# A change to a kernel

A Trainium2 kernel in raw Bass. Each change is traced through the code before it is run; then its result is given, and at the end why.

## The inputs

From the reference program:

~~~python
D_MODEL = 1024
BATCH = 1
SEQ = 128
DEPTH = 2
DEC_BATCH = 1
DEC_SEQ = 512
PAST_LEN = 128
GRID_W = 64
EPS = 1e-6
N_MOD = 6
SSD_HEADDIM = 64
SSD_HEADS = D_MODEL // SSD_HEADDIM
SSD_INNER = SSD_HEADS * SSD_HEADDIM
SSD_GROUPS = 2
SSD_STATE = 128
SSD_CONV_W = 3
SSD_CHUNK = 128
SSD_XBC = SSD_INNER + 2 * SSD_GROUPS * SSD_STATE
SC_WIDTH = D_MODEL
SC_CONV_W = 3
MIX0_IN = SSD_INNER + SSD_XBC + 2 * SSD_HEADS + 3 * SC_WIDTH
MIX0_OUT = SSD_INNER + SC_WIDTH
NA_HEAD_DIM = 64
NA_HEADS = D_MODEL // NA_HEAD_DIM
NA_INNER = NA_HEADS * NA_HEAD_DIM
NA_KH = 8
NA_KW = 16
Q_BLOCK = 128
D_FF = ((8 * D_MODEL // 3 + 255) // 256) * 256
FFN_CONV_W = 3
N_SSD_LAYERS = (DEPTH + 1) // 2
N_NA_LAYERS = DEPTH // 2
kernel_name = 'hybrid_ssd_conv_natten_prefix_dit_step'
~~~

## The kernel

This version passes the check below. Parts that the changes do not touch are left out, as marked.

~~~python
from contextlib import ExitStack, contextmanager
import concourse.bass as bass
from concourse import mybir
F32 = mybir.dt.float32
F32R = mybir.dt.float32r
I32 = mybir.dt.int32
ALU = mybir.AluOpType
ACT = mybir.ActivationFunctionType
P = 128
D = 1024
C = D // P
NCTX, NLAT = 128, 512
PAD = 4
LAT0 = NCTX + PAD
T = LAT0 + NLAT
HALF = T // 2
NB0 = HALF - LAT0
HEADS, HD, NS = 16, 64, 128
GROUPS = 2
LC = NLAT // P
NC = LC + 1
EPS = 1e-6
GRID_W = 64
ROWS = NLAT // GRID_W
QW, SPAN = 16, 32
QB = GRID_W // QW
DR, DC = 15, 31
TABW = 64
BIG = 1e30
MIX_STEPS = 10
FF = 2816
FC = FF // P
FA = 12
FB = FC - FA
KINDS = 5
K_DA, K_SUM, K_DT, K_END, K_DEC = range(KINDS)
RAW, RING = 2, 4
# ... lines 38 to 40 left out
OWN = 3
UNITS = 2 * NC
# ... lines 43 to 49 left out
QKV_SLOTS = 3 * C
# ... lines 51 to 54 left out
FFN_SLOTS = 2 * FC + 2 * 2 * C
SLOT_FFN = [SLOT_OUT + OUT_SLOTS, SLOT_OUT + OUT_SLOTS + FFN_SLOTS + QKV_SLOTS + NA_SLOTS]
SLOT_QKV = SLOT_FFN[0] + FFN_SLOTS
SLOT_NA = SLOT_QKV + QKV_SLOTS
ALL_SLOTS = SLOT_FFN[1] + FFN_SLOTS
TILE_MIX = IN_SLOTS
TILE_OUT = TILE_MIX + MIX_SLOTS
FFN_TILES = 2 * FC + 2 * C
TILE_FFN = [TILE_OUT + C, TILE_OUT + C + FFN_TILES + QKV_SLOTS + C]
TILE_QKV = TILE_FFN[0] + FFN_TILES
TILE_NA = TILE_QKV + QKV_SLOTS
# ... lines 66 to 71 left out
XBC = 12
WIN = [32, 24, 8, 0]
BTYPE = [0, 1, 1, 2]
# ... lines 75 to 78 left out
    def did(self, ins):
        ins.then_inc(self.sem, 1)
        self.n += 1
    def wait(self):
        self.eng.wait_ge(self.sem, self.base + self.n)
    def then_wait(self, ins):
        self.did(ins)
        self.wait()
    @contextmanager
    def loop(self, count, per):
        start = self.base + self.n
        with self.eng.Fori(0, count) as i:
            self.base, self.n = start + i * per, 0
            yield i
            assert self.n == per, f"steps per iteration: {self.n}"
        self.base, self.n = start + count * per, 0
def trunk(nc, x_prompt, x_sample, state_ssd, cache_k, cache_v, c, c_ctx, ada_w, ada_b, norm_mix_g, norm_ffn_g,
# ... lines 96 to 100 left out
    with ExitStack() as ctx:
        def sb(name, shape, dt=F32):
            return ctx.enter_context(nc.sbuf_tensor(name, shape, dt))
        def sem(name):
            return ctx.enter_context(nc.semaphore(name))
# ... lines 106 to 110 left out
        act_hi = sb("act_hi", [P, C * T], F32R)
        outs_at = -(-nc.sbuf_base // 32) * 32
        act_lo = sb("act_lo", [P, C * T], F32R)
        assert nc.sbuf_base == outs_at + C * T * 4, (nc.sbuf_base, outs_at)
        ident = sb("ident", [P, P])
# ... lines 116 to 123 left out
        wb = nc.alloc_sbuf_tensor_at("wb", [P, 2, 2], F32, offset=tri_at + 384)
# ... lines 125 to 139 left out
        def at(name, off, shape, dt=F32):
            n = 4
            for s in shape[1:]:
                n *= s
            assert off + n <= arena_bytes, (name, off + n, arena_bytes)
            return nc.alloc_sbuf_tensor_at(name, shape, dt, offset=at_base + off)
        CT = C * T * 4
        X0 = 2 * CT + 4 * T * 4
# ... lines 148 to 178 left out
        def mix(name, shape, dt=F32):
# ... lines 180 to 209 left out
        fg = [at("fg0", FA * T * 4, [P, T + 2]), at("fg1", FA * T * 4 + ROW, [P, T + 2])]
        ft = [at("ft0", FA * T * 4 + 2 * ROW, [P, T]), at("ft1", FA * T * 4 + 3 * ROW, [P, T])]
        fe = [at("fe0", FA * T * 4 + 4 * ROW, [P, T]), at("fe1", FA * T * 4 + 5 * ROW, [P, T])]
        fa = [at("fa0", FA * T * 4 + 6 * ROW, [P, T]), at("fa1", AFTER + FA * T * 4, [P, T])]
        TQ = NLAT + NCTX
# ... lines 215 to 244 stand in the diff
        S = {n: sem(n) for n in (
            "raw_loaded0 raw_loaded1 high_split low_split slot_used tile_free0 tile_free1 params_loaded "
            "tokens_loaded table_loaded table_stored consts_ready table_ready dskip_loaded par_transposed "
            "par_ready first_loaded0 first_loaded1 first_loaded2 first_loaded3 first_loaded4 first_loaded5 "
            "first_loaded6 first_loaded7 dtrow_ready ya_ready csil_ready x_transposed x_scaled x_copied ada_loaded "
            "ada_used row_copied mod_turned first_summed first_copied first_turned nt_ready dskip_ready mod_ready "
            "squares_ready squares_used squares_summed roots_ready token_inverse rinv_spread scaled_ready rinv_ready pool_scaled act_high "
            "act_ready x_spilled x_reloaded wdt_loaded wdt_ready dt_summed sc_ready sums_ready group_summed "
# ... lines 253 to 261 stand in the diff
        PIECES = [(0, 0, NCTX, 0, 1), (0, LAT0, HALF, LAT0, 0), (1, 0, HALF, HALF, 0)]
        STREAMS = [(0, NCTX, 1), (LAT0, T, 0)]
# ... lines 264 to 269 stand in the diff
        def rows(dram, k0, k1, col):
            return dram.rearrange("(k p) n -> p k n", p=P)[:, k0:k1, bass.ds(col, P)]
        w_in, w_out = ssd_w_in[0], mix0_w_out[0]
        w_qkv, w_no = na_w_qkv[0], na_w_out[0]
        FPARTS = [(0, FA), (FA, FB)]
        @block.sync
        def _(sp):
            def weights(b, i, s, src, nk=C):
                if not (isinstance(i, int) and b + 4 * i + s < RAW):
                    sp.wait_ge(S["low_split"], b + s - RAW + 1 + 4 * i)
                dst = raw[:, s % RAW, 0:nk * P].rearrange("p (k n) -> p k n", k=nk)
                sp.dma_start(dst, src).then_inc(S[f"raw_loaded{s % RAW}"], 16)
            def params(tile_row, src):
                t, r = tile_row // P, tile_row % P
                n = src.shape[0]
                sp.dma_start(prow[r:r + n, t, :], src).then_inc(S["params_loaded"], 16)
# ... lines 286 to 319 left out
            def ada_load(step, q, lay, sec):
# ... lines 321 to 323 left out
                src = bass.AP(tensor=ada_w.tensor, offset=sec * D + (lay * D + 2 * q * P) * wide, ap=[[wide, P], [P * wide, 2], [1, D]])
# ... lines 325 to 342 left out
            for lay, j0, j1, sec0 in ((0, 0, MODS - 2, 2), (1, MODS - 2, C - 1, 2 - MODS)):
                if j0 == 0:
                    mix_loads(0, 0, 2, lambda s: mix_weights(1, s))
                with sp.Fori(max(j0, 1), j1) as j:
                    src = state_of(j)
# ... lines 348 to 353 left out
            for i in range(C // 2):
                for q in range(2):
                    step = 2 * i + q
# ... lines 357 to 379 left out
            sp.dma_start(x_dram, x[:]).then_inc(S["x_spilled"], 16)
# ... lines 381 to 383 left out
            def window_load(hh, windows):
                for r in range(ROWS):
                    sp.dma_start(win[QW * r:QW * r + QW, hh], windows[r]).then_inc(S[f"win_loaded{hh}"], 16)
# ... lines 387 to 390 left out
            sp.wait_ge(S["act_ready"], 4 * C)
            sp.wait_ge(S["squares_summed"], 4)
            sp.wait_ge(S["x_spilled"], 32)
            sp.wait_ge(S["table_stored"], 16)
            sp.dma_start(kc[:], cache_k[0, 0].rearrange("s h d -> s (h d)")).then_inc(S["caches_loaded"], 16)
            sp.dma_start(vc[:], cache_v[0, 0].rearrange("s h d -> s (h d)")).then_inc(S["caches_loaded"], 16)
# ... lines 397 to 400 left out
            with sp.Fori(0, 2) as i:
                qkv_weights(2, i)
            for s in range(4):
                weights(SLOT_NA, 0, s, rows(w_no, 0, C, s * P))
            with sp.Fori(0, C - 1) as i:
                for hh in range(2):
# ... lines 407 to 413 stand in the diff
                weights(SLOT_NA + 4, 0, s, rows(w_no, 0, C, (4 + s) * P))
            ffn_loads(1)
            for q, n in enumerate(OUT_DVE):
                sp.wait_ge(S["out_scaled"], q + 1)
                dst = y_sample[0, n * P:n * P + P, :] if n < LC else y_prompt[0]
                sp.dma_start(dst, outs[:, n, :]).then_inc(S["stored"], 16)
        @block.gpsimd
        def _(pool):
# ... lines 422 to 429 left out
            st.wait()
            g.affine_select(out=ident[:], in_=ident[:], compare_op=ALU.not_equal, fill=1.0, base=0, pattern=[[-1, P]], channel_multiplier=1)
            for n, (op, sign) in enumerate(((ALU.is_ge, 1), (ALU.is_ge, -1), (ALU.is_gt, 1), (ALU.is_gt, -1))):
                last = g.affine_select(out=tri[:, n, :], in_=tri[:, n, :], compare_op=op, fill=0.0, base=0,
                                       pattern=[[sign, P]], channel_multiplier=-sign)
            last.then_inc(S["consts_ready"], 1)
            g.iota(qi[:, 0:1], pattern=[[0, 1]], base=0, channel_multiplier=1)
            g.iota(qi[:, 1:1 + SPAN], pattern=[[1, SPAN]], base=0, channel_multiplier=0).then_inc(S["consts_ready"], 1)
            def low(b, i, s):
                pool.wait_ge(S["high_split"], b + s + 1 + 4 * i)
                g.tensor_tensor(w_lo[:, s], raw[:, s % RAW], w_hi[:, s], ALU.subtract).then_inc(S["low_split"], 1)
# ... lines 441 to 447 left out
            with pool.Fori(0, (SLOT_QKV - SLOT_FFN[0]) // 4) as i:
                for s in range(4):
                    low(SLOT_FFN[0] + 4, i, s)
            with pool.Fori(0, (SLOT_NA - SLOT_QKV) // 4 - 1) as i:
                for s in range(4):
                    low(SLOT_QKV + 4, i, s)
            pool.wait_ge(S["x_spilled"], 32)
# ... lines 455 to 464 stand in the diff
                        m = masks[:, t, :].rearrange("p (k c) -> p k c", k=2).unsqueeze(2).broadcast_to([P, 2, ROWS, QW])
                        last = g.tensor_tensor(dst, w, m, ALU.add)
                    last.then_inc(S["bias_ready"], 1)
            with pool.Fori(0, NA_SLOTS // 4) as i:
                for s in range(4):
                    low(SLOT_NA + 4, i, s)
            with pool.Fori(0, (ALL_SLOTS - SLOT_FFN[1]) // 4 - 1) as i:
                for s in range(4):
                    low(SLOT_FFN[1] + 4, i, s)
        def chunk_of(buf, k, cols=slice(0, T)):
            return buf[:, k * T + cols.start:k * T + cols.stop]
        @block.tensor
        def _(pe):
            t = nc.tensor
            def half_slot(tset, s, ks, src_hi, src_lo, first, last, k0=0, before=None, frees=False):
                for k in ks:
                    if before is not None:
                        pe.wait_ge(S[before[0]], before[1] + k)
                    hi, lo = w_hi[:, s, k * P:k * P + P], w_lo[:, s, k * P:k * P + P]
                    start, stop = first and k == ks[0], last and k == ks[-1]
                    for h in range(2):
                        cols = slice(h * HALF, h * HALF + HALF)
# ... lines 487 to 489 left out
                    for h in range(2):
                        cols = slice(h * HALF, h * HALF + HALF)
                        mm = t.matmul(ps[:, 2 * tset + h, 0:HALF], lo, chunk_of(src_hi, k0 + k, cols), start=False, stop=stop)
                    if frees and not stop:
                        mm.then_inc(S["act_free"], 1)
                return mm
            def slot_ready(b, i, s):
                pe.wait_ge(S["low_split"], b + s + 1 + 4 * i)
            def tile_free(tb, per, i, k):
# ... lines 499 to 508 stand in the diff
                    half_slot(k % 2, s, range(C // 2), act_hi, act_lo, True, False, before=before)
                    between()
                    mm = half_slot(k % 2, s, range(C // 2, C), act_hi, act_lo, False, True, before=before)
                mm.then_inc(S["slot_used"], 1)
# ... lines 513 to 578 left out
            for k in range(C):
                pe.wait_ge(S["act_ready"], k + 1)
                for h in range(2):
                    out, cols = ps[0:2 * HEADS, 5 + h, 0:HALF], slice(h * HALF, h * HALF + HALF)
# ... lines 583 to 629 left out
            def mixer_pair(j0, i, more=True):
# ... lines 631 to 688 left out
                for n in range(LC):
                    cols = slice(n * P, n * P + P)
                    for r in range(4):
                        for h in range(2):
                            hc = slice(64 * h, 64 * h + 64)
                            lhs = xdw[:, r, n, hc] if r < 2 else hin[:, r - 2, n, hc]
# ... lines 695 to 740 left out
            def ffn(lay):
                b, tb, ready = SLOT_FFN[lay], TILE_FFN[lay], lay * FC
                for f0, nf in FPARTS:
# ... lines 744 to 748 left out
                    b, tb, ready = b + 2 * nf, tb + 2 * nf, ready + nf
                    def down_tile(i, m, between=None):
                        k = m % 2
                        for q in range(2):
# ... lines 753 to 757 left out
                            half_slot(k, (2 * m + q) % RING, range(nf // 2), f_hi, f_lo, q == 0, q == 1, k0=q * (nf // 2),
                                      before=("ffn_ready", ready - nf + q * (nf // 2) + 1) if k == 0 else None
                                      ).then_inc(S["slot_used"], 1)
# ... lines 761 to 771 left out
                    b, tb = b + 2 * C, tb + C
            def turn_out(i, k):
# ... lines 774 to 776 left out
                for n in range(LC):
                    t.transpose(ps[:, 4 + k, n * P:n * P + P], gx[:, k, LAT0 + n * P:LAT0 + n * P + P], ident[:])
                t.transpose(ps[:, 6 + k, 0:P], gx[:, k, 0:NCTX], ident[:]).then_inc(S["gx_turned"], 1)
            ffn(0)
            def v_windows(i, s):
                pe.wait_ge(S["v_windowed"], 4 * i + s + 1)
                pe.wait_ge(S["v_taken"], 4 * i + s + 1)
                bank = 4 + 2 * (s % 2)
                for w in range(8):
# ... lines 786 to 876 stand in the diff
            token_sums(0, 0).then_inc(S["token_sums"], 1)
        @block.scalar
        def _(act):
            a = nc.scalar.activation
            st = Steps(act, S["act"])
            def split(b, i, s):
                act.wait_ge(S[f"raw_loaded{s % RAW}"], slot16(b, i, s))
                if not (isinstance(i, int) and b + s + 4 * i < RING):
                    act.wait_ge(S["slot_used"], b + s - RING + 1 + 4 * i)
                a(w_hi[:, s], raw[:, s % RAW], ACT.Copy).then_inc(S["high_split"], 1)
            def used(b, i, s):
                act.wait_ge(S["slot_used"], b + s + 1 + 4 * i)
            def square(n, src, c, first=None):
# ... lines 890 to 893 left out
                a(sq[:], src[:, bass.ds(c * T, T)], ACT.Square).then_inc(S["squares_ready"], 1)
# ... lines 895 to 900 left out
            def inverse(n):
                bank = 2 if n == 0 else 6
                dst = spread if n in DEFERRED else rinv
# ... lines 904 to 907 left out
            def scaled_high(n, c):
                if isinstance(c, int) and c == 0 or not isinstance(c, int):
                    act.wait_ge(S["scale_ready"], n)
                for lo, hi, stream in STREAMS:
                    ins = a(act_hi[:, bass.ds(c * T + lo, hi - lo)], x[:, bass.ds(c * T + lo, hi - lo)], ACT.Copy,
                            scale=scale_a[:].rearrange("p c s -> p (c s)")[:, bass.ds(2 * c + stream, 1)])
# ... lines 914 to 951 left out
            def first_piece(dst, c, lo, hi, stream):
                return a(dst, xn[:, c * T + lo:c * T + hi], ACT.Identity, scale=scale_a[:, c, stream:stream + 1],
                         bias=mod[:, 0, c, stream:stream + 1])
# ... lines 955 to 1050 left out
            def tiles_added(n, b, tb, last_slot, splits):
                def turn(i, splits):
                    for s in range(4):
                        if splits and not (n == 3 and s in last_slot):
                            split(b + 4, i, s)
                        if s in last_slot:
                            k = last_slot.index(s)
                            act.wait_ge(S[f"tile_free{k}"], tb // 2 + 1 + i)
                            square(n, x, 2 * i + k, first=scaled_high if n == 3 else None)
                            if splits and n == 3:
                                split(b + 4, i, s)
                            if n == 5:
                                act.wait_ge(S["gx_turned"], 2 * i + k + 1)
                                a(gx[:, k], x[:, bass.ds((2 * i + k) * T, T)], ACT.Copy, scale=par[:, bass.ds(R_FIN + k + 2 * i, 1)]
                                  ).then_inc(S["gx_ready"], 1)
# ... lines 1066 to 1095 left out
            def ffn(lay):
                b, tb = SLOT_FFN[lay], TILE_FFN[lay]
                f = lay * FC
                for f0, nf in FPARTS:
                    with act.Fori(0, nf // 2) as i:
                        for k in range(2):
# ... lines 1102 to 1109 left out
                            ins.then_inc(S["ffn_gelu"], 1)
                            act.wait_ge(S["ffn_up"], n)
                            a(f_hi[:, bass.ds((2 * i + k) * T, T)], fa[k][:], ACT.Copy).then_inc(S["ffn_high"], 1)
# ... lines 1113 to 1119 left out
                    b, tb = b + 2 * C, tb + C
# ... lines 1121 to 1123 left out
            act.sem_inc(S["v_taken"], 2)
            def v_taken(i, s):
                act.wait_ge(S["v_transposed"], 4 * i + s + 1)
                for h in range(2):
                    ins = a(vtok[:, 4 * h:4 * h + 4, bass.ds((4 * i + s) * P, P)],
                            ps[:, 4 + 2 * (s % 2) + h, :].rearrange("p (w n) -> p w n", w=4), ACT.Copy)
                ins.then_inc(S["v_taken"], 1)
            with act.Fori(0, 2) as i:
                for s in range(4):
                    split(SLOT_QKV + 4, i, s)
                    v_taken(i, s)
# ... lines 1135 to 1179 stand in the diff
                for s in range(4):
                    m = 4 * part + s
                    if m < C - 1:
                        split(SLOT_NA + 4 * part + 4, 0, s)
                    else:
                        for c0 in range(C - 1):
                            act.wait_ge(S["act_free"], 4 * (C - 1) + c0 + 1)
                            scaled_high(4, c0)
                    act.wait_ge(S[f"tile_free{s % 2}"], (TILE_NA + m) // 2 + 1)
# ... lines 1189 to 1200 left out
            for n in OUT_ACT:
                st.then_wait(a(outs[:, n, :], outs[:, n, :], ACT.Copy, scale=rinv_t[:, n, 0:1]))
# ... lines 1203 to 1205 left out
        def _(dve):
            v = nc.vector
            st = Steps(dve, S["dve"])
            tt, ts, stt = v.tensor_tensor, v.tensor_scalar, v.scalar_tensor_tensor
            def used(b, i, s):
                dve.wait_ge(S["slot_used"], b + s + 1 + 4 * i)
# ... lines 1212 to 1253 left out
            for h in range(2):
                hp = slice(64 * h, 64 * h + 64)
# ... lines 1256 to 1291 left out
            dve.sem_inc(S["scale_ready"], 1)
# ... lines 1293 to 1589 left out
            def ffn(lay):
                b, tb, f = SLOT_FFN[lay], TILE_FFN[lay], lay * FC
# ... lines 1592 to 1596 left out
                for f0, nf in FPARTS:
                    with st.loop(nf // 2, 6) as i:
                        for k in range(2):
# ... lines 1600 to 1617 left out
                            cols = bass.ds((2 * i + k) * T, T)
                            tt(f_lo[:, cols], fa[k][:], f_hi[:, cols], ALU.subtract).then_inc(S["ffn_ready"], 1)
                    b, tb = b + 2 * nf, tb + 2 * nf
# ... lines 1621 to 1643 left out
                    b, tb = b + 2 * C, tb + C
# ... lines 1645 to 1651 left out
            def take(k, dst, off, lat, pieces):
                v.tensor_copy(wb[:, k, :], ps[:, 2 * k, NCTX:LAT0:PAD - 1])
                for bank, lo, hi, col0, at_ in pieces:
                    src, by = ps[:, 2 * k + bank, lo:hi], spread[:, col0:col0 + hi - lo]
                    if lat and bank + lo > 0:
                        src, by = ps[:, 2 * k + bank, hi - 1::-1][:, 0:hi - lo], spread[:, col0 + hi - lo - 1:col0 - 1:-1]
                    ins = tt(dst[:, bass.ds(off + at_, hi - lo)], src, by, ALU.mult)
                ins.then_inc(S[f"tile_free{k}"], 1)
            REVERSED = [(1, 0, HALF, HALF, 0), (0, LAT0, HALF, LAT0, HALF), (0, 0, NCTX, 0, NLAT)]
            FORWARD = [(0, LAT0, HALF, LAT0, 0), (1, 0, HALF, HALF, NB0), (0, 0, NCTX, 0, NLAT)]
            dve.wait_ge(S["x_spilled"], 32)
            dve.wait_ge(S["rinv_ready"], 4)
            with dve.Fori(0, 2) as i:
                for s in range(4):
# ... lines 1666 to 1668 left out
                    dve.wait_ge(S[f"tile_free{k}"], (TILE_QKV + s) // 2 + 1 + 2 * i)
                    dve.wait_ge(S["v_taken"], 4 * i + s + 2)
                    flat = vs[:, 0:NLAT]
                    windows = bass.AP(tensor=flat.tensor, offset=flat.offset, ap=[flat.ap[0], [8, 7], [GRID_W, ROWS], [1, QW]])
                    ts(vwin[:, 0:7 * P].rearrange("p (w r c) -> p w r c", w=7, r=ROWS), windows, wb[:, k, 1:2], None, ALU.add)
                    ts(vwin[:, 7 * P:8 * P], vs[:, NLAT:TQ], wb[:, k, 0:1], None, ALU.add).then_inc(S["v_windowed"], 1)
                    dve.wait_ge(S["v_windowed"], 4 * i + s + 1)
            with dve.Fori(0, 2) as i:
                for s in range(4):
                    k, off = s % 2, (4 * i + s) * TQ
                    used(SLOT_QKV + C, i, s)
                    take(k, kt, off, True, REVERSED)
# ... lines 1681 to 1767 stand in the diff
            deferred_start(4)
            for m in range(C):
                residual(SLOT_NA + m + 1, m % 2, m, MODS + 2, 4 if m < C - 1 else None)
                if m == C - 2:
# ... lines 1772 to 1778 left out
            v.reciprocal(rinv_t, root_t).then_inc(S["token_roots"], 1)
            dve.wait_ge(S["token_roots"], 2)
            for n in OUT_DVE:
                ts(outs[:, n, :], outs[:, n, :], rinv_t[:, n, 0:1], None, ALU.mult).then_inc(S["out_scaled"], 1)
# ... lines 1783 to 1796 left out
    for i, shape in enumerate(_OUTS):
# ... lines 1798 to 1801 left out
~~~

## The check

Each version is built for the chip and then run in the instruction-level simulator with its race detector on. The run must end, and the outputs must be finite and agree with the reference within bounds. A version can fail by a data race, a semaphore race, a deadlock, NaN or inf, wrong values, a read of memory that it has not written, or a refusal by the build. The simulator fills memory that was never written with NaN and refuses most reads of bytes that still belong to an earlier tile. The race detector takes semaphore waits and drains, with what follows from them, as order. Queue order serves between TensorE's matmuls and transposes, except in the row-tile case below; on another engine it does not order a compute instruction's write after an earlier compute instruction's read, whatever the distance. It also counts as data races, when nothing orders them, two engines on one PSUM bank and 32-partition quadrant, reads included; two matmuls from different row tiles of one tiling mode into one bank and quadrant; and two Pool instructions in which different Q7 cores both read or both write the same 16 partitions, the cores being counted from each operand's start partition. A wait on an engine's compute instruction covers its earlier compute instructions. Most reads of SBUF or PSUM bytes last written under another tensor's name are refused, padding included.

## Change 1, to the kernel above

~~~diff
--- before.py
+++ after.py
@@ -215,30 +215,28 @@
         kt = at("kt", 0, [P, C * TQ])
         qt = at("qt", C * TQ * 4, [P, C * TQ])
         vwin = at("vwin", 2 * C * TQ * 4, [P, 8 * P])
-        sbf = at("sbf", 2 * C * TQ * 4, [P, 2, 384])
+        spread_sums = at("spread_sums", 2 * C * TQ * 4, [P, TQ])
         kct = at("kct", 2 * C * TQ * 4 + 2 * TQ * 4, [P, C * P])
-        ao = [X0]
+        na_at = [X0]
         def na(name, shape, dt=F32):
             n = 4
             for s in shape[1:]:
                 n *= s
-            t = at(name, ao[0], shape, dt)
-            ao[0] += (n + 31) // 32 * 32
+            t = at(name, na_at[0], shape, dt)
+            na_at[0] += (n + 31) // 32 * 32
             return t
         bias = na("bias", [P, 2, 3, 384])
         vs = na("vs", [P, TQ])
-        qz = na("qz", [P, 2, TQ])
-        kx = vs[:, 0:P]
-        ot = na("ot", [P, NC, P])
-        sums = na("sums", [P, 2, NC])
-        nmax = na("nmax", [P, 2])
-        rsum = na("rsum", [P, 2, NC])
+        ao = vs
+        sums = na("sums", [P, 2 * C * NC])
+        nmax = na("nmax", [P, 2, 2])
+        rsum = na("rsum", [P, 2, NC, 2])
         win = na("win", [P, 2, ROWS, 48])
         vtok = na("vtok", [P, 8, D])
         vc = na("vc", [P, D])
         kc = na("kc", [P, D])
-        pbf = na("pbf", [P, 2, 384])
-        ptb = na("ptb", [P, 2, 384])
+        sp_ = na("sp", [P, 2, 2, 384])
+        ptb = na("ptb", [P, 2, 2, 384])
         outs = nc.alloc_sbuf_tensor_at("outs", [P, NC, D], F32, offset=outs_at)
         gx = at("gx", N0 + 2 * ROW, [P, 2, T])
         ps = ctx.enter_context(nc.psum_tensor("ps", [P, 8, 512], F32))
@@ -253,9 +251,9 @@
             "group_ready prep_ready xtok_ready xtok_taken ctok_ready ctok_taken rows_ready rows_exp seg_ready "
             "seg_exp m_ready hf_ready hf_taken hb_ready hb_taken y_ready cstate_ready cstate_taken cstate_stored "
             "h0_loaded gate_tanh csil_tanh sums_exp dt_exp a_exp wdt_high yb_high xin_ready conv_scaled conv_ready "
-            "conv_tanh scale_ready act_free ffn_mid ffn_up ffn_conv ffn_gelu ffn_ready ffn_high yb_ready q_taken v_windowed v_transposed v_taken "
+            "conv_tanh scale_ready act_free ffn_mid ffn_up ffn_conv ffn_gelu ffn_ready ffn_high yb_ready q_ready keys_ready keys_turned keys_out v_windowed v_transposed v_taken "
             "caches_loaded kc_transposed kc_ready attn_copied scores_ready scores_taken probs_ready pt_ready "
-            "pt_copied o_ready o_taken o_transposed o_high o_low win_loaded0 win_loaded1 bias_ready bias_used "
+            "pt_copied_act pt_copied_dve o_ready sums_inverted sums_spread sums_copied lat_scaled ctx_scaled o_high o_low win_loaded0 win_loaded1 bias_ready "
             "gx_ready gx_turned out_copied token_sums token_roots out_scaled stored k_stored dve act pool").split()}
         V = lambda s: ps[:, 2 * s:2 * s + 2, 0:HALF]
         F = lambda a: a.rearrange("p (b n) -> p b n", b=2)
@@ -264,6 +262,12 @@
         HALVES = [(0, NCTX + PAD // 2), (NCTX + PAD // 2, T)]
         SCALED = [0, 0]
         DEFERRED = {2: (3, 4, R_NFFN), 3: (MODS, MODS + 1, R_NMIX + C), 4: (MODS + 3, MODS + 4, R_NFFN + C)}
+        BLOCKS = C * NC
+        ON_ACT = [n % NC < 3 for n in range(BLOCKS)]
+        def copied(n, h):
+            if h == 1 and ON_ACT[n]:
+                return "pt_copied_act", sum(ON_ACT[:n + 1])
+            return "pt_copied_dve", n + 1 + sum(not q for q in ON_ACT[:n + (h == 1)])
         block = ctx.enter_context(nc.Block())
         def slot16(b, i, s):
             return 16 * ((b + s) // RAW + 1) + 16 * (4 // RAW) * i
@@ -407,7 +411,7 @@
                     windows = windows_of(2 * i + 2 + hh)
                     sp.wait_ge(S["bias_ready"], 2 * i + hh + 1)
                     window_load(hh, windows)
-            sp.wait_ge(S["o_low"], C + 1)
+            sp.wait_ge(S["o_low"], C)
             sp.wait_ge(S["k_stored"], 32)
             sp.dma_start(x[:], x_dram).then_inc(S["x_reloaded"], 16)
             for s in range(4):
@@ -455,10 +459,11 @@
             for s in range(4):
                 low(SLOT_NA, 0, s)
             pool.wait_ge(S["attn_copied"], 1)
-            with pool.Fori(0, C) as i:
+            for i in range(C):
                 for hh in range(2):
                     pool.wait_ge(S[f"win_loaded{hh}"], 128 * i + 128)
-                    pool.wait_ge(S["bias_used"], 2 * i + hh + 1)
+                    if i > 0:
+                        pool.wait_ge(S["scores_taken"], 2 * (NC * (i - 1) + LC - 1) + hh + 1)
                     for t in range(3):
                         dst = bias[:, hh, t, 0:256].rearrange("p (k r c) -> p k r c", k=2, r=ROWS)
                         w = win[:, hh, :, TSTART[t]:TSTART[t] + SPAN].rearrange("p r (k c) -> p k r c", k=2)
@@ -499,10 +504,11 @@
                 n = tb + k
                 if not (isinstance(i, int) and n + per * i < 2):
                     pe.wait_ge(S[f"tile_free{k % 2}"], n // 2 + (per // 2) * i)
-            def whole_tile(b, i, s, tb, per, k, norm=None, frees=False, between=None):
+            def whole_tile(b, i, s, tb, per, k, norm=None, frees=False, between=None, before=None):
                 slot_ready(b, i, s)
                 tile_free(tb, per, i, k)
-                before = ("act_ready", C * norm + 1) if norm is not None else None
+                if norm is not None:
+                    before = ("act_ready", C * norm + 1)
                 if between is None:
                     mm = half_slot(k % 2, s, range(C), act_hi, act_lo, True, True, before=before, frees=frees)
                 else:
@@ -786,91 +792,103 @@
                     mm = t.transpose(ps[:, bank + w // 4, (w % 4) * P:(w % 4) * P + P], vwin[:, w * P:w * P + P], ident[:])
                 mm.then_inc(S["v_transposed"], 1)
             first_tiles(3, SLOT_QKV, TILE_QKV, after=lambda s: v_windows(0, s - 1) if s > 0 else None)
-            v_windows(0, 3)
             for s in range(4):
                 whole_tile(SLOT_QKV, 1, s, TILE_QKV, 4, s)
-                if s > 0:
-                    v_windows(1, s - 1)
-            v_windows(1, 3)
-            pe.wait_ge(S["caches_loaded"], 32)
-            pe.wait_ge(S["v_taken"], 2 + C)
-            for n in range(C):
-                mm = t.transpose(ps[:, 4 + n // 4, (n % 4) * P:(n % 4) * P + P], kc[:, n * P:n * P + P], ident[:])
-            mm.then_inc(S["kc_transposed"], 1)
-            for part in (1, 2):
-                with pe.Fori(0, 2) as i:
-                    for s in range(4):
-                        whole_tile(SLOT_QKV + part * C, i, s, TILE_QKV + part * C, 4, s)
-            for s in range(2):
-                pe.wait_ge(S[f"tile_free{s}"], TILE_NA // 2)
-            pe.wait_ge(S["v_taken"], 2 + C)
-            def scores(i, u):
-                h, b = u // NC, u % NC
+                v_windows((3 + s) // 4, (3 + s) % 4)
+            for part, i in ((1, 0), (1, 1), (2, 0), (2, 1)):
+                for s in range(4):
+                    whole_tile(SLOT_QKV + part * C, i, s, TILE_QKV + part * C, 4, s)
+                    if (part, i, s) == (1, 0, 0):
+                        v_windows(1, 3)
+                    if (part, i, s) == (1, 0, 1):
+                        pe.wait_ge(S["caches_loaded"], 32)
+                        pe.wait_ge(S["v_taken"], 2 + C)
+                        for n in range(C):
+                            mm = t.transpose(ps[:, 4 + n // 4, (n % 4) * P:(n % 4) * P + P], kc[:, n * P:n * P + P], ident[:])
+                        mm.then_inc(S["kc_transposed"], 1)
+                    if (part, i, s) == (2, 0, 1):
+                        pe.wait_ge(S["keys_ready"], C)
+                        for n in range(C):
+                            mm = t.transpose(ps[:, 6 + n // 4, (n % 4) * P:(n % 4) * P + P], kt[:, n * TQ + NLAT:n * TQ + TQ], ident[:])
+                        mm.then_inc(S["keys_turned"], 1)
+            def scores(n):
+                i, b = n // NC, n % NC
+                if n < 2:
+                    pe.wait_ge(S[f"tile_free{n}"], TILE_NA // 2)
+                if n > 0:
+                    pe.wait_ge(S["scores_taken"], 2 * n - 1)
                 if b == 0:
-                    pe.wait_ge(S["q_taken"], 2 * i + h + 1)
-                pe.wait_ge(S["scores_taken"], 10 * i + u + 1)
-                q = qz[:, h, b * P:b * P + P]
+                    pe.wait_ge(S["q_ready"], i + 1)
+                if n == 0:
+                    pe.wait_ge(S["kc_ready"], 1)
                 if b < LC:
-                    src = kt[:, bass.ds(i * TQ + WIN[b], NLAT - GRID_W + SPAN)]
-                    grid = bass.AP(tensor=src.tensor, offset=src.offset, ap=[src.ap[0], [QW, 2], [GRID_W, ROWS], [1, QW]])
-                    t.matmul(ps[:, u % 2, 0:256], q, grid, start=True, stop=True)
-                    mm = t.matmul(ps[:, u % 2, 256:384], q, kct[:, bass.ds(i * P, P)], start=True, stop=True)
+                    for h in range(2):
+                        hp = slice(64 * h, 64 * h + 64)
+                        src = kt[hp, i * TQ + WIN[b]:i * TQ + WIN[b] + NLAT - GRID_W + SPAN]
+                        grid = bass.AP(tensor=src.tensor, offset=src.offset, ap=[src.ap[0], [QW, 2], [GRID_W, ROWS], [1, QW]])
+                        t.matmul(ps[:, (2 * n + h) % 3, 0:256], qt[hp, i * TQ + b * P:i * TQ + b * P + P], grid, start=True, stop=True)
+                for h in range(2):
+                    hp = slice(64 * h, 64 * h + 64)
+                    keys = kct[hp, i * P:i * P + P] if b < LC else kt[hp, i * TQ + NLAT:i * TQ + TQ]
+                    mm = t.matmul(ps[:, (2 * n + h) % 3, 256:384], qt[hp, i * TQ + b * P:i * TQ + b * P + P], keys, start=True, stop=True)
+                mm.then_inc(S["scores_ready"], 1)
+            def turn(n):
+                for h in range(2):
+                    pe.wait_ge(S["probs_ready"], 2 * n + h + 1)
+                    if n >= 1:
+                        sem_, count = copied(n - 1, h)
+                        pe.wait_ge(S[sem_], count)
+                    for k in range(3) if n % NC < LC else [2]:
+                        mm = t.transpose(ps[:, 3 + h, k * P:k * P + P], sp_[:, n % 2, h, k * P:k * P + P], ident[:])
+                    mm.then_inc(S["pt_ready"], 1)
+            def values(n):
+                i, b = n // NC, n % NC
+                for h in range(2):
+                    sem_, count = copied(n, h)
+                    pe.wait_ge(S[sem_], count)
+                if b == 0 and i >= 1:
+                    pe.wait_ge(S["lat_scaled"], i)
+                if b == LC and i == 0:
+                    pe.wait_ge(S["keys_out"], 1)
+                if b == LC and i >= 1:
+                    pe.wait_ge(S["ctx_scaled"], i)
+                for k in range(3) if b < LC else [2]:
+                    for h in range(2):
+                        cols = slice(i * P + 64 * h, i * P + 64 * h + 64)
+                        lhs = vtok[:, 7, cols] if b == LC else vc[:, cols] if k == 2 else vtok[:, WIN[b] // 8 + 2 * k, cols]
+                        out = ps[64 * h:64 * h + 64, 5 if b < LC else 7, b % LC * P:b % LC * P + P]
+                        mm = t.matmul(out, lhs, ptb[:, n % 2, h, k * P:k * P + P], start=(k == 0 or b == LC), stop=(k == 2))
+                mm.then_inc(S["o_ready"], 1)
+            def spread_rows(i, ctx):
+                pe.wait_ge(S["sums_inverted"], 2 * i + ctx + 1)
+                if ctx:
+                    blocks = [LC]
+                    if i >= 1:
+                        pe.wait_ge(S["sums_copied"], 2 * i)
                 else:
-                    mm = t.matmul(ps[:, u % 2, 256:384], q, kt[:, bass.ds(i * TQ + NLAT, NCTX)], start=True, stop=True)
-                mm.then_inc(S["scores_ready"], 1)
-            def turn(i, u):
-                pe.wait_ge(S["probs_ready"], 10 * i + u + 3)
-                pe.wait_ge(S["pt_copied"], 10 * i + u + 1)
-                for k in range(3) if u % NC < LC else [2]:
-                    mm = t.transpose(ps[:, 2 + u % 2, k * P:k * P + P], pbf[:, u % 2, k * P:k * P + P], ident[:])
-                mm.then_inc(S["pt_ready"], 1)
-            def values(i, u):
-                h, b = u // NC, u % NC
-                pe.wait_ge(S["pt_copied"], 10 * i + u + 3)
-                if b == 0:
-                    pe.wait_ge(S["o_taken"], 2 * i + h + 1)
-                out, cols = ps[:, 4 + h, b * 64:b * 64 + 64], bass.ds(i * P + 64 * h, 64)
-                if b < LC:
-                    for k in range(2):
-                        t.matmul(out, ptb[:, u % 2, k * P:k * P + P], vtok[:, WIN[b] // 8 + 2 * k, cols], start=(k == 0), stop=False)
-                    mm = t.matmul(out, ptb[:, u % 2, 256:384], vc[:, cols], start=False, stop=True)
-                else:
-                    mm = t.matmul(out, ptb[:, u % 2, 256:384], vtok[:, 7, cols], start=True, stop=True)
-                mm.then_inc(S["o_ready"], 1)
-            def turn_outputs(i):
-                pe.wait_ge(S["o_taken"], 2 * i + 4)
-                pe.wait_ge(S["o_low"], i + 1)
-                for n in range(LC):
-                    t.transpose(ps[:, 6, n * P:n * P + P], ot[:, n, :], ident[:])
-                t.transpose(ps[:, 7, P:2 * P], kx, ident[:])
-                t.transpose(ps[:, 7, 0:P], ot[:, LC, :], ident[:]).then_inc(S["o_transposed"], 1)
-            def step(i, u, last=None):
-                scores(i, u)
-                for lag, work in ((2, turn), (3, values)):
-                    if u >= lag:
-                        work(i, u - lag)
-                    elif last is not None:
-                        work(last, u - lag + UNITS)
-            for u in range(NC):
-                step(0, u)
-            with pe.Fori(0, C - 1) as i:
-                for u in range(NC, UNITS):
-                    step(i, u)
-                for u in range(NC):
-                    step(i + 1, u, i)
-                turn_outputs(i)
-            for u in range(NC, UNITS):
-                step(C - 1, u)
-            turn(C - 1, UNITS - 2)
-            values(C - 1, UNITS - 3)
-            turn(C - 1, UNITS - 1)
-            values(C - 1, UNITS - 2)
-            values(C - 1, UNITS - 1)
-            turn_outputs(C - 1)
-            pe.wait_ge(S["o_low"], C + 1)
+                    blocks = range(LC)
+                    if i >= 1:
+                        pe.wait_ge(S["sums_copied"], 2 * i - 1)
+                    else:
+                        pe.wait_ge(S["keys_out"], 1)
+                for b in blocks:
+                    for h in range(2):
+                        out = ps[64 * h:64 * h + 64, 7 if ctx else 6, P if ctx else b * P:2 * P if ctx else b * P + P]
+                        mm = t.matmul(out, rsum[:, i % 2, b, h:h + 1].broadcast_to([P, 64]), ident[:], start=True, stop=True)
+                mm.then_inc(S["sums_spread"], 1)
+            for n in range(BLOCKS + 3):
+                if n < BLOCKS:
+                    scores(n)
+                if 2 <= n < BLOCKS + 2:
+                    values(n - 2)
+                if n >= NC and n % NC < 2:
+                    spread_rows(n // NC - 1, n % NC)
+                if 1 <= n < BLOCKS + 1:
+                    turn(n - 1)
             for part in range(2):
                 for s in range(4):
-                    whole_tile(SLOT_NA + 4 * part, 0, s, TILE_NA + 4 * part, 4, s, frees=4 * part + s == C - 1)
+                    whole_tile(SLOT_NA + 4 * part, 0, s, TILE_NA + 4 * part, 4, s, frees=4 * part + s == C - 1,
+                               before=("o_low", 1) if part == 0 and s == 0 else None)
             ffn(1)
             pe.wait_ge(S["squares_used"], 6 * C)
             pe.wait_ge(S["tile_free0"], (TILE_FFN[1] + FFN_TILES) // 2)
@@ -1135,45 +1153,42 @@
             act.wait_ge(S["kc_transposed"], 1)
             a(kct[:].rearrange("p (b n) -> p b n", b=2), ps[:, 4:6, :], ACT.Copy).then_inc(S["kc_ready"], 1)
             only_splits(SLOT_QKV + C, 4)
-            act.sem_inc(S["probs_ready"], 2)
-            act.sem_inc(S["pt_copied"], 2)
-            def probs(i, u):
-                act.wait_ge(S["scores_taken"], 10 * i + u + 3)
-                act.wait_ge(S["pt_ready"], 10 * i + u + 1)
-                c0 = 0 if u % NC < LC else 256
-                a(pbf[:, u % 2, c0:384], sbf[:, u % 2, c0:384], ACT.Exp, scale=-1.0, bias=nmax[:, u % 2:u % 2 + 1],
-                  accum_out=sums[:, u // NC, u % NC:u % NC + 1]).then_inc(S["probs_ready"], 1)
-            def pt_copy(i, u):
-                act.wait_ge(S["pt_ready"], 10 * i + u + 3)
-                act.wait_ge(S["o_ready"], 10 * i + u + 1)
-                c0 = 0 if u % NC < LC else 256
-                a(ptb[:, u % 2, c0:384], ps[:, 2 + u % 2, c0:384], ACT.Copy).then_inc(S["pt_copied"], 1)
+            def probs(n, h):
+                act.wait_ge(S["scores_taken"], 2 * n + h + 1)
+                c0 = 0 if n % NC < LC else 256
+                a(sp_[:, n % 2, h, c0:384], sp_[:, n % 2, h, c0:384], ACT.Exp, scale=-1.0, bias=nmax[:, n % 2, h:h + 1],
+                  accum_out=sums[:, 2 * n + h:2 * n + h + 1]).then_inc(S["probs_ready"], 1)
+            def turned_copy(n):
+                if ON_ACT[n]:
+                    act.wait_ge(S["pt_ready"], 2 * n + 2)
+                    if n >= 2:
+                        act.wait_ge(S["o_ready"], n - 1)
+                    c0 = 0 if n % NC < LC else 256
+                    a(ptb[:, n % 2, 1, c0:384], ps[:, 4, c0:384], ACT.Copy).then_inc(S["pt_copied_act"], 1)
+            def spread_copy(i, ctx):
+                act.wait_ge(S["sums_spread"], 2 * i + ctx + 1)
+                if i >= 1:
+                    act.wait_ge(S["ctx_scaled" if ctx else "lat_scaled"], i)
+                dst, src = (spread_sums[:, NLAT:TQ], ps[:, 7, P:2 * P]) if ctx else (spread_sums[:, 0:NLAT], ps[:, 6, :])
+                a(dst, src, ACT.Copy).then_inc(S["sums_copied"], 1)
             def outputs_high(i):
-                act.wait_ge(S["o_transposed"], i + 1)
-                a(act_hi[:, bass.ds(i * T + LAT0, NLAT)].rearrange("p (r b c) -> p b r c", r=ROWS, b=QB),
-                  ps[:, 6, :].rearrange("p (b r c) -> p b r c", b=QB, r=ROWS), ACT.Copy)
-                a(act_hi[:, bass.ds(i * T, NCTX)], ps[:, 7, 0:NCTX], ACT.Copy).then_inc(S["o_high"], 1)
-            def attend(i, u, last=None):
-                if u >= 2:
-                    pt_copy(i, u - 2)
-                elif last is not None:
-                    pt_copy(last, u - 2 + UNITS)
-                probs(i, u)
-            for u in range(NC):
-                attend(0, u)
-            with act.Fori(0, C - 1) as i:
-                for u in range(NC, UNITS):
-                    attend(i, u)
-                for u in range(NC):
-                    attend(i + 1, u, i)
-                outputs_high(i)
-            for u in range(NC, UNITS):
-                attend(C - 1, u)
-            for u in (UNITS - 2, UNITS - 1):
-                pt_copy(C - 1, u)
-            outputs_high(C - 1)
+                act.wait_ge(S["ctx_scaled"], i + 1)
+                a(act_hi[:, i * T + LAT0:i * T + T].rearrange("p (r b c) -> p b r c", r=ROWS, b=QB),
+                  ao[:, 0:NLAT].rearrange("p (b r c) -> p b r c", b=QB, r=ROWS), ACT.Copy)
+                a(act_hi[:, i * T:i * T + NCTX], ao[:, NLAT:TQ], ACT.Copy).then_inc(S["o_high"], 1)
+            for n in range(BLOCKS + NC):
+                i, b = n // NC - 1, n % NC
+                if n < BLOCKS:
+                    probs(n, 0)
+                    probs(n, 1)
+                if 1 <= n <= BLOCKS:
+                    turned_copy(n - 1)
+                if i >= 0 and b < 2:
+                    spread_copy(i, b)
+                if i >= 0 and b == 3:
+                    outputs_high(i)
             act.dma_start(new_v[0, 0].rearrange("s h d -> s (h d)"), vtok[:, 7, :]).then_inc(S["k_stored"], 16)
-            act.wait_ge(S["o_low"], C + 1)
+            act.wait_ge(S["keys_out"], 1)
             act.dma_start(new_k[0, 0].rearrange("s h d -> s (h d)"), kc[:]).then_inc(S["k_stored"], 16)
             act.wait_ge(S["k_stored"], 32)
             for part in range(2):
@@ -1681,87 +1696,82 @@
                     dve.wait_ge(S[f"tile_free{k}"], (TILE_QKV + C + s) // 2 + 1 + 2 * i)
                     for lo, hi, stream in ((0, NLAT, 1), (NLAT, TQ, 0)):
                         cols = bass.ds(off + lo, hi - lo)
-                        ts(kt[:, cols], kt[:, cols], wb[:, k, stream:stream + 1], None, ALU.add)
+                        ins = ts(kt[:, cols], kt[:, cols], wb[:, k, stream:stream + 1], None, ALU.add)
+                    ins.then_inc(S["keys_ready"], 1)
             dve.wait_ge(S["x_spilled"], 32)
             v.memset(bias[:].rearrange("p h t n -> p (h t) n")[:, :, 256:384], 0.0).then_inc(S["attn_copied"], 1)
-            dve.sem_inc(S["bias_used"], 2)
-            dve.sem_inc(S["scores_taken"], 2)
-            dve.sem_inc(S["pt_ready"], 2)
-            dve.sem_inc(S["o_ready"], 2)
-            dve.sem_inc(S["o_taken"], 2)
-            dve.sem_inc(S["o_low"], 1)
-            st.then_wait(v.memset(qz[:], 0.0))
-            with st.loop(2, 8) as i:
-                for s in range(4):
-                    k, off = s % 2, (4 * i + s) * TQ
-                    used(SLOT_QKV + 2 * C, i, s)
-                    take(k, qt, off, False, FORWARD)
-                    dve.wait_ge(S[f"tile_free{k}"], (TILE_QKV + 2 * C + s) // 2 + 1 + 2 * i)
-                    for lo, hi, stream in ((0, NLAT, 1), (NLAT, TQ, 0)):
-                        cols = bass.ds(off + lo, hi - lo)
-                        st.did(ts(qt[:, cols], qt[:, cols], wb[:, k, stream:stream + 1], HD ** -0.5, ALU.add, ALU.mult))
-            st.wait()
-            for s in range(2):
-                dve.wait_ge(S[f"tile_free{s}"], TILE_NA // 2)
-            dve.wait_ge(S["kc_ready"], 1)
-            def queries(i, h):
-                hp = slice(64 * h, 64 * h + 64)
-                v.tensor_copy(qz[hp, h, 0:NLAT].rearrange("p (b r c) -> p b r c", b=QB, r=ROWS),
-                              qt[hp, bass.ds(i * TQ, NLAT)].rearrange("p (r b c) -> p b r c", r=ROWS, b=QB))
-                v.tensor_copy(qz[hp, h, NLAT:TQ], qt[hp, bass.ds(i * TQ + NLAT, NCTX)]).then_inc(S["q_taken"], 1)
-            def scored(i, u):
-                h, blk = u // NC, u % NC
-                if blk == 0:
-                    dve.wait_ge(S["bias_ready"], 2 * i + h + 1)
-                dve.wait_ge(S["scores_ready"], 10 * i + u + 1)
-                dve.wait_ge(S["probs_ready"], 10 * i + u + 1)
-                v.memset(sums[:, h, blk:blk + 1], 0.0)
-                c0 = 0 if blk < LC else 256
-                bt = BTYPE[blk] if blk < LC else 0
-                v.tensor_tensor_reduce(sbf[:, u % 2, c0:384], ps[:, u % 2, c0:384], bias[:, h, bt, c0:384], -1.0, BIG,
-                                       ALU.add, ALU.min, nmax[:, u % 2:u % 2 + 1]).then_inc(S["scores_taken"], 1)
-                if blk == NC - 1:
-                    dve.wait_ge(S["scores_taken"], 10 * i + u + 3)
-                    dve.sem_inc(S["bias_used"], 1)
-            def normalized(i, h):
-                dve.wait_ge(S["probs_ready"], 10 * i + NC * (h + 1) + 2)
-                st.then_wait(v.reciprocal(rsum[:, h, :], sums[:, h, :]))
-                dve.wait_ge(S["o_ready"], 10 * i + NC * (h + 1) + 2)
-                tt(ot[:, :, 64 * h:64 * h + 64], ps[:, 4 + h, 0:NC * 64].rearrange("p (n d) -> p n d", n=NC),
-                   rsum[:, h, :].unsqueeze(2).broadcast_to([P, NC, 64]), ALU.mult).then_inc(S["o_taken"], 1)
-            def keys_out(i):
-                v.tensor_copy(kx, kt[:, bass.ds(i * TQ + NLAT, NCTX)])
+            st.then_wait(v.memset(sums[:], 0.0))
+            for m in range(C):
+                k = m % 2
+                dve.wait_ge(S["slot_used"], SLOT_QKV + 2 * C + m + 1)
+                take(k, vs, 0, False, FORWARD)
+                dve.wait_ge(S[f"tile_free{k}"], (TILE_QKV + 2 * C + m) // 2 + 1)
+                q0 = m * TQ
+                ts(qt[:, q0:q0 + NLAT].rearrange("p (b r c) -> p b r c", b=QB, r=ROWS), vs[:, 0:NLAT].rearrange("p (r b c) -> p b r c", r=ROWS, b=QB),
+                   wb[:, k, 1:2], HD ** -0.5, ALU.add, ALU.mult)
+                ts(qt[:, q0 + NLAT:q0 + TQ], vs[:, NLAT:TQ], wb[:, k, 0:1], HD ** -0.5, ALU.add, ALU.mult).then_inc(S["q_ready"], 1)
+                dve.wait_ge(S["q_ready"], m + 1)
+                if m == 2:
+                    dve.wait_ge(S["keys_turned"], 1)
+                    v.tensor_copy(kc[:].rearrange("p (b n) -> p b n", b=2), ps[:, 6:8, :]).then_inc(S["keys_out"], 1)
+            def scored(n, h):
+                if n % NC == 0:
+                    dve.wait_ge(S["bias_ready"], 2 * (n // NC) + h + 1)
+                if h == 0:
+                    dve.wait_ge(S["scores_ready"], n + 1)
+                if n >= 2:
+                    dve.wait_ge(S["pt_ready"], 2 * (n - 2) + h + 1)
+                c0 = 0 if n % NC < LC else 256
+                bt = BTYPE[n % NC] if n % NC < LC else 0
+                v.tensor_tensor_reduce(sp_[:, n % 2, h, c0:384], ps[:, (2 * n + h) % 3, c0:384], bias[:, h, bt, c0:384], -1.0, BIG,
+                                       ALU.add, ALU.min, nmax[:, n % 2, h:h + 1]).then_inc(S["scores_taken"], 1)
+            def turned_copy(n):
+                for h in range(2):
+                    if h == 1 and ON_ACT[n]:
+                        continue
+                    dve.wait_ge(S["pt_ready"], 2 * n + h + 1)
+                    if n >= 2:
+                        dve.wait_ge(S["o_ready"], n - 1)
+                    c0 = 0 if n % NC < LC else 256
+                    v.tensor_copy(ptb[:, n % 2, h, c0:384], ps[:, 3 + h, c0:384]).then_inc(S["pt_copied_dve"], 1)
+            def inverted(i, ctx):
+                dve.wait_ge(S["probs_ready"], 2 * NC * i + 2 * (NC if ctx else LC))
+                if i >= 2:
+                    dve.wait_ge(S["sums_spread"], 2 * (i - 2) + ctx + 1)
+                u0, u1 = (2 * LC, 2 * NC) if ctx else (0, 2 * LC)
+                v.reciprocal(rsum[:, i % 2].rearrange("p b h -> p (b h)")[:, u0:u1], sums[:, 2 * NC * i + u0:2 * NC * i + u1]
+                             ).then_inc(S["sums_inverted"], 1)
+            def scaled_out(i, ctx):
+                dve.wait_ge(S["sums_copied"], 2 * i + ctx + 1)
+                dve.wait_ge(S["o_ready"], NC * i + LC + ctx)
+                if i >= 1:
+                    dve.wait_ge(S["o_high"], i)
+                    dve.wait_ge(S["o_low"], i)
+                if ctx:
+                    tt(ao[:, NLAT:TQ], ps[:, 7, 0:P], spread_sums[:, NLAT:TQ], ALU.mult).then_inc(S["ctx_scaled"], 1)
+                else:
+                    tt(ao[:, 0:NLAT], ps[:, 5, :], spread_sums[:, 0:NLAT], ALU.mult).then_inc(S["lat_scaled"], 1)
             def outputs_low(i):
                 dve.wait_ge(S["o_high"], i + 1)
-                v.tensor_copy(kc[:, bass.ds(i * P, P)], ps[:, 7, P:2 * P])
-                lat = bass.ds(i * T + LAT0, NLAT)
-                tt(act_lo[:, lat].rearrange("p (r b c) -> p b r c", r=ROWS, b=QB), ps[:, 6, :].rearrange("p (b r c) -> p b r c", b=QB, r=ROWS),
+                lat, cx = slice(i * T + LAT0, i * T + T), slice(i * T, i * T + NCTX)
+                tt(act_lo[:, lat].rearrange("p (r b c) -> p b r c", r=ROWS, b=QB), ao[:, 0:NLAT].rearrange("p (b r c) -> p b r c", b=QB, r=ROWS),
                    act_hi[:, lat].rearrange("p (r b c) -> p b r c", r=ROWS, b=QB), ALU.subtract)
-                cx = bass.ds(i * T, NCTX)
-                tt(act_lo[:, cx], ps[:, 7, 0:NCTX], act_hi[:, cx], ALU.subtract).then_inc(S["o_low"], 1)
-            def second_head(i, more):
-                for u in range(NC, UNITS):
-                    scored(i, u)
-                    if u == NC and more:
-                        queries(i + 1, 0)
-                    if u == UNITS - 2:
-                        keys_out(i)
-                        normalized(i, 0)
-            queries(0, 0)
-            queries(0, 1)
-            for u in range(NC):
-                scored(0, u)
-            with st.loop(C - 1, 2) as i:
-                second_head(i, True)
-                queries(i + 1, 1)
-                for u in range(NC):
-                    scored(i + 1, u)
-                    if u == 3:
-                        normalized(i, 1)
-                outputs_low(i)
-            second_head(C - 1, False)
-            normalized(C - 1, 1)
-            outputs_low(C - 1)
+                tt(act_lo[:, cx], ao[:, NLAT:TQ], act_hi[:, cx], ALU.subtract).then_inc(S["o_low"], 1)
+            for n in range(BLOCKS + NC):
+                i, b = n // NC - 1, n % NC
+                if n < BLOCKS:
+                    scored(n, 0)
+                    scored(n, 1)
+                if i >= 0 and 1 <= b < 3:
+                    scaled_out(i, b - 1)
+                if 1 <= n <= BLOCKS:
+                    turned_copy(n - 1)
+                if n < BLOCKS and b == LC:
+                    inverted(n // NC, 0)
+                if i >= 0 and b == 0:
+                    inverted(i, 1)
+                if i >= 0 and b == 4:
+                    outputs_low(i)
             dve.wait_ge(S["x_reloaded"], 32)
             dve.wait_ge(S["k_stored"], 32)
             new_sum()
~~~

### Trace

1. The diff, hunk by hunk.
- Buffers: `sbf` becomes `spread_sums`. `qz`, `kx` and `ot` go, `ao` is `vs`, `sums`, `nmax` and `rsum` grow, and `sp_` and `ptb` hold two blocks by two heads.
- Semaphores: 5 names go and 11 come. `BLOCKS`=40, `ON_ACT` and `copied()` are new.
- SP waits `o_low` for C. Pool unrolls and waits on `scores_taken`.
- PE: `before` argument, later `v_windows`, key transposes into banks 6-7. Scores become K=64 in banks (2n+h)%3, turns use banks 3-4, values banks 5 and 7, row spreads banks 6 and 7.
- ACT: in-place exp, a share of the copies, `spread_copy`, `outputs_high` from `ao`.
- DVE: Q through `vs`, `keys_out`, then a new 45-step schedule.

2. Space. Dropping 5120 (`qz`), 2560 (`ot`), 64+32+64 and 2·3072 gives 13984 bytes. The new items take 320+32+96+6144+6144 = 12736. The region shrinks by 1248. `spread_sums` is 2560 bytes and `kct` starts 5120 above it, so they do not meet. `kct` ends at 40960+5120+4096 = 50176, below X0 = 51520.

3. Moved addresses. `vtok` moves from X0+22688 to X0+15296, so if `x` sits at X0 (20608 bytes) they now overlap. Is `x` still read when ACT writes `vtok`? DVE waits `x_spilled` 32 before the V loop, and ACT waits `v_transposed`, which follows `v_windowed`. The norm's scaling reads of `x` precede `act_ready`, on which the V tiles wait, and its squares of `x` precede `v_windowed`, since DVE waits `squares_ready` for them before the V loop. The reload waits `o_low` 8 and `k_stored` 32, after every reader of `vtok`, `ao` and `rsum`. `vc` and `kc` land at X0+48064 to 56256, mostly inside the old `vtok`. Their load waits `act_ready` 4C and `squares_summed` 4; the remaining placements are in left-out lines.

4. V phase order. PE does `v_windows(m)` after tile m+1. ACT issues split t, then the take of t-4. Tile 5 needs split 5, behind take 0, and `v_windows(0,0)` precedes tile 5. Tile 9 needs take 4, and `v_windows` 4 ran after tile 5. `v_taken` 10 is asked only after `v_windows(1,3)`. No cycle.

5. Keys. PE waits `keys_ready` 8, then transposes into banks 6-7. ACT's last `v_taken` reads there were covered by the wait for 10. DVE copies at m==2 after `keys_turned`, which also covers PE's earlier read of `kc`. The next PE writes are `spread_rows(0,0)` in bank 6 and `values(4)` in bank 7, and both wait `keys_out` 1.

6. Q through `vs`. Can `take` for m+1 overwrite `vs` or `wb` while `ts` still reads? `dve.wait_ge(S["q_ready"], m + 1)` stands between. Before m=0, `st.then_wait(v.memset(sums[:], 0.0))` covers the K loop's reads of `wb`. The `tile_free` wait covers `take`'s writes before `ts` reads. Only `vs[0:640]` is written and read, in full.

7. Score banks. Heads start at partitions 0 and 64, so they are different row tiles. Block 0 uses banks 0,1; block 1 uses 2,0; block 2 uses 1,2. Bank 0 passes from head 0 of block 0 to head 1 of block 1. `scores(1)` waits `scores_taken` 1, exactly that read. `scores(2)` waits 3, covering bank 1 (second take) and bank 2 (third). In general h=1 of n writes the bank of h=0 of n-1, covered by 2n-1, and DVE may still read bank (2n-1)%3, which block n's h=0 uses at (2n)%3 and h=1 at (2n+1)%3: neither equals it. No two row tiles meet in one bank unordered.

8. Are K=64 operands consistent? `qt[hp]`, `kt[hp]` and `kct[hp]` all start at 64h. The grid reaches 16+448+15 = 479 inside a 480-wide slice, and 32+480 = 512 stays in the latent part.

9. Turn and copy. `turn(n)` waits `copied(n-1,h)`. For n=4, h=1 (DVE): 5 + 1 = 6, the sixth DVE copy (blocks 0-3 h0, block 4 h0, h1). For n=5, h=0: 6+1 = 7, right. ACT at n=5: 4, right. `ptb[n%2]` is rewritten after `o_ready` n-1, that is `values(n-2)`. `sp_` and `nmax` are rewritten after `pt_ready` 2(n-2)+h+1, which follows the exp.

10. Values. K=128, M=64, column halves; `start` at k=0 clears only bits in that half's quadrants, and the earlier blocks' sums are complete. Bank 5 is reused after `lat_scaled` i, bank 7 after `ctx_scaled` i. In bank 7 ACT reads after `sums_spread` and DVE only after `sums_copied` 2i+2, so the two never meet. Bank 6 is rewritten after `sums_copied` 2i-1.

11. Sums. Accumulators sit at 2n+h; `rsum` slot 2b+h of i reads 10i+2b+h, the same index. The memset is waited on by DVE, and ACT's first accumulate follows `scores_taken`. The broadcast stationary gives rsum[q] on 64 output rows, matching `ao` as channel by query. `rsum[i%2]` is reused after `sums_spread` 2(i-2)+ctx+1.

12. Deadlock, by hand. PE at n=5 needs `sums_inverted` 1, from DVE at n=4 after `turned_copy(3)`, fed by `turn(3)` at PE n=4. PE n=6 needs 2, from DVE n=5 after `turned_copy(4)`, fed by `turn(4)` at PE n=5. DVE n=6 needs `sums_copied` 1 (ACT n=5) and `o_ready` 4 (`values(3)`, PE n=5). PE n=7 needs `lat_scaled` 1 (DVE n=6, placed before `turned_copy(5)`). `outputs_high(0)` is ACT n=8, `outputs_low(0)` DVE n=9, and `scaled_out(1,0)` is n=11. The end: `values(39)` and `spread_rows(7,1)` at PE n=41, `outputs_high(7)` at 43, `outputs_low(7)` at 44. All close.

13. `ao` reuse waits `o_high` i and `o_low` i. `spread_sums` reuse waits `lat_scaled` or `ctx_scaled` i. Pool's bias rewrite for i=1 waits 7+hh, the take of block 3; the context block reads only 256:384, which Pool never writes.

14. After attention. The first output tile waits `o_low` k+1 for each k, so up to 8. Banks 0-2 were drained since `turn(39)` waited `probs_ready` 80, and bank 3 since `values(39)` waited on its copy. `tile_free` counts are unchanged: Q still adds four to each.

15. Weighing. No fault is found. The riskiest new access is the score bank rotation between row tiles, closed by `pe.wait_ge(S["scores_taken"], 2 * n - 1)`. What remains open is the moved `vc`/`kc` against buffers in left-out lines, and builder acceptance of the step-0 stationary operand, on which the Trainium skill does not say. The forecast is a pass.

Verdict before the run: it passes the check (chance of passing: 77 in 100).

### Result

The version passed the check. It also gave the right result on a Trainium2 chip.

## Why change 1 passed

A near version failed with a data race:

~~~text
PsumBankConflict: PSUM bank conflict (core 0): DVE READ(ps) and the earlier PE WRITE(ps) both use PSUM bank 0, partitions 0-31, and nothing orders them: the earlier instruction is PE instruction #8280 and engine DVE is only synchronized with PE instructions through #8277.
Prior Instruction I-6169 :  PE Matmult wait:S[sums_inverted]>=1 out=[dt.float32@ps_set+384:[[4096, 64], [1, 128]]] in=[dt.float32@ident_set:[[128, 128], [1, 128]], dt.float32@rsum_124_set:[[20, 128], [0, 64]]] start_tensor_calc=True stop_tensor_calc=True tile_size=(128, 64) tile_position=(0, 0) 
[cut]
~~~

From that version to this one (the hunks that bear on the fault; 5 others are left out):

~~~diff
--- before.py
+++ after.py
@@ -816,6 +816,6 @@
                 if n < 2:
                     pe.wait_ge(S[f"tile_free{n}"], TILE_NA // 2)
-                else:
-                    pe.wait_ge(S["scores_taken"], 2 * (n - 1))
+                if n > 0:
+                    pe.wait_ge(S["scores_taken"], 2 * n - 1)
                 if b == 0:
                     pe.wait_ge(S["q_ready"], i + 1)
@@ -827,9 +827,9 @@
                         src = kt[hp, i * TQ + WIN[b]:i * TQ + WIN[b] + NLAT - GRID_W + SPAN]
                         grid = bass.AP(tensor=src.tensor, offset=src.offset, ap=[src.ap[0], [QW, 2], [GRID_W, ROWS], [1, QW]])
-                        t.matmul(ps[:, 2 * (n % 2) + h, 0:256], qt[hp, i * TQ + b * P:i * TQ + b * P + P], grid, start=True, stop=True)
+                        t.matmul(ps[:, (2 * n + h) % 3, 0:256], qt[hp, i * TQ + b * P:i * TQ + b * P + P], grid, start=True, stop=True)
                 for h in range(2):
                     hp = slice(64 * h, 64 * h + 64)
                     keys = kct[hp, i * P:i * P + P] if b < LC else kt[hp, i * TQ + NLAT:i * TQ + TQ]
-                    mm = t.matmul(ps[:, 2 * (n % 2) + h, 256:384], qt[hp, i * TQ + b * P:i * TQ + b * P + P], keys, start=True, stop=True)
+                    mm = t.matmul(ps[:, (2 * n + h) % 3, 256:384], qt[hp, i * TQ + b * P:i * TQ + b * P + P], keys, start=True, stop=True)
                 mm.then_inc(S["scores_ready"], 1)
             def turn(n):
@@ -847,24 +847,32 @@
                     sem_, count = copied(n, h)
                     pe.wait_ge(S[sem_], count)
-                if b == 0 and i >= 2:
-                    pe.wait_ge(S["o_scaled"], i - 1)
-                if b == 0 and i < 2:
+                if b == 0 and i >= 1:
+                    pe.wait_ge(S["lat_scaled"], i)
+                if b == LC and i == 0:
                     pe.wait_ge(S["keys_out"], 1)
                 if b == LC and i >= 1:
-                    pe.wait_ge(S["o_scaled"], i)
+                    pe.wait_ge(S["ctx_scaled"], i)
                 for k in range(3) if b < LC else [2]:
                     for h in range(2):
                         cols = slice(i * P + 64 * h, i * P + 64 * h + 64)
                         lhs = vtok[:, 7, cols] if b == LC else vc[:, cols] if k == 2 else vtok[:, WIN[b] // 8 + 2 * k, cols]
-                        out = ps[64 * h:64 * h + 64, 6 + i % 2, b * P:b * P + P] if b < LC else ps[64 * h:64 * h + 64, 4, 384:512]
+                        out = ps[64 * h:64 * h + 64, 5 if b < LC else 7, b % LC * P:b % LC * P + P]
                         mm = t.matmul(out, lhs, ptb[:, n % 2, h, k * P:k * P + P], start=(k == 0 or b == LC), stop=(k == 2))
                 mm.then_inc(S["o_ready"], 1)
-            def spread_rows(i):
-                pe.wait_ge(S["sums_inverted"], i + 1)
-                if i >= 1:
-                    pe.wait_ge(S["sums_copied"], i)
-                for b in range(NC):
+            def spread_rows(i, ctx):
+                pe.wait_ge(S["sums_inverted"], 2 * i + ctx + 1)
+                if ctx:
+                    blocks = [LC]
+                    if i >= 1:
+                        pe.wait_ge(S["sums_copied"], 2 * i)
+                else:
+                    blocks = range(LC)
+                    if i >= 1:
+                        pe.wait_ge(S["sums_copied"], 2 * i - 1)
+                    else:
+                        pe.wait_ge(S["keys_out"], 1)
+                for b in blocks:
                     for h in range(2):
-                        out = ps[64 * h:64 * h + 64, b if b < LC else 5, 384:512]
+                        out = ps[64 * h:64 * h + 64, 7 if ctx else 6, P if ctx else b * P:2 * P if ctx else b * P + P]
                         mm = t.matmul(out, rsum[:, i % 2, b, h:h + 1].broadcast_to([P, 64]), ident[:], start=True, stop=True)
                 mm.then_inc(S["sums_spread"], 1)
@@ -874,6 +882,6 @@
                 if 2 <= n < BLOCKS + 2:
                     values(n - 2)
-                if n >= NC + 1 and n % NC == 1:
-                    spread_rows(n // NC - 1)
+                if n >= NC and n % NC < 2:
+                    spread_rows(n // NC - 1, n % NC)
                 if 1 <= n < BLOCKS + 1:
                     turn(n - 1)
@@ -1157,13 +1165,13 @@
                         act.wait_ge(S["o_ready"], n - 1)
                     c0 = 0 if n % NC < LC else 256
-                    a(ptb[:, n % 2, 1, c0:384], ps[:, 5, c0:384], ACT.Copy).then_inc(S["pt_copied_act"], 1)
-            def spread_copy(i):
-                act.wait_ge(S["sums_spread"], i + 1)
+                    a(ptb[:, n % 2, 1, c0:384], ps[:, 4, c0:384], ACT.Copy).then_inc(S["pt_copied_act"], 1)
+            def spread_copy(i, ctx):
+                act.wait_ge(S["sums_spread"], 2 * i + ctx + 1)
                 if i >= 1:
-                    act.wait_ge(S["o_scaled"], i)
-                a(spread_sums[:, 0:NLAT].rearrange("p (b q) -> p b q", b=LC), ps[:, 0:LC, 384:512], ACT.Copy)
-                a(spread_sums[:, NLAT:TQ], ps[:, 5, 384:512], ACT.Copy).then_inc(S["sums_copied"], 1)
+                    act.wait_ge(S["ctx_scaled" if ctx else "lat_scaled"], i)
+                dst, src = (spread_sums[:, NLAT:TQ], ps[:, 7, P:2 * P]) if ctx else (spread_sums[:, 0:NLAT], ps[:, 6, :])
+                a(dst, src, ACT.Copy).then_inc(S["sums_copied"], 1)
             def outputs_high(i):
-                act.wait_ge(S["o_scaled"], i + 1)
+                act.wait_ge(S["ctx_scaled"], i + 1)
                 a(act_hi[:, i * T + LAT0:i * T + T].rearrange("p (r b c) -> p b r c", r=ROWS, b=QB),
                   ao[:, 0:NLAT].rearrange("p (b r c) -> p b r c", b=QB, r=ROWS), ACT.Copy)
@@ -1716,5 +1724,5 @@
                 c0 = 0 if n % NC < LC else 256
                 bt = BTYPE[n % NC] if n % NC < LC else 0
-                v.tensor_tensor_reduce(sp_[:, n % 2, h, c0:384], ps[:, 2 * (n % 2) + h, c0:384], bias[:, h, bt, c0:384], -1.0, BIG,
+                v.tensor_tensor_reduce(sp_[:, n % 2, h, c0:384], ps[:, (2 * n + h) % 3, c0:384], bias[:, h, bt, c0:384], -1.0, BIG,
                                        ALU.add, ALU.min, nmax[:, n % 2, h:h + 1]).then_inc(S["scores_taken"], 1)
             def turned_copy(n):
~~~

The risk is a PE matmul entering a bank that another engine reads; the message's rule counts bank and partitions, not columns. The near version spread the inverted sums with `ps[64 * h:64 * h + 64, b if b < LC else 5, 384:512]`: the spare columns of the score banks 0-3 and, for the context block, of the turn bank 5. At n=6 PE issues `scores(6)` into banks 0 and 1, `values(4)` (two matmuls), then the first spread matmul into bank 0. DVE's `scored(6, 0)`, the likely reader, waits for `scores_ready` 7 and `pt_ready` 9, and PE sets both before the spread. The ids fit: synchronized through #8277, two matmuls, then #8280. Nothing ordered that spread against the read, although its columns are disjoint.

Here the latent spread has bank 6 to itself and the context spread goes to `ps[..., 7, P:2 * P]`. Bank 6 is rewritten only after `sums_copied` 2i-1. In bank 7, DVE's read waits `sums_copied` 2i+2, so it follows ACT's. PE's next `values` there waits `ctx_scaled`, and the next context spread is queued behind it. Of the two banks needed, one is freed by keeping the latent values in bank 5 alone instead of `6 + i % 2`. The other is freed by rotating scores through `(2 * n + h) % 3`, which `pe.wait_ge(S["scores_taken"], 2 * n - 1)` keeps safe: the one take still open is in bank (2n-1)%3, which block n does not write.

The trace in hindsight. The forecast was right. Steps 7 and 10 decided it: the three-bank rotation, and the ownership of banks 6 and 7.

Step 9 is false twice. "5 + 1 = 6, the sixth DVE copy (blocks 0-3 h0, block 4 h0, h1)": `ON_ACT` is false for blocks 3 and 4, so the count is 5+2 = 7, the seventh copy. "For n=5, h=0: 6+1 = 7" should be 6+2 = 8. `copied()` is nevertheless consistent with DVE's order.

The pass settles for the checker the moved `vc` and `kc` of step 3, which rested on left-out lines, and the step-0 stationary operand; the correct chip result supports both.

To carry over. When small matmul results are placed in the unused columns of a PSUM bank, list every other engine's reads and writes of that bank and quadrant between the write and its neighbours. A wait for the scores' own matmul does not order a later matmul into the same bank.
